# A change to a kernel

A Trainium2 kernel in Tile for eight cores. Each change is traced through the code before it is run; then its result is given, and at the end why.

## The inputs

From the reference program:

~~~python
D_MODEL = 1024
BATCH = 1
SEQ = 1024
DEPTH = 1
GRID_W = 64
CTX_LEN = 256
EPS = 1e-6
SSD_HEADS = 16
SSD_HEAD_DIM = 64
SSD_INNER = SSD_HEADS * SSD_HEAD_DIM
SSD_GROUPS = 2
SSD_HPG = SSD_HEADS // SSD_GROUPS
SSD_STATE = 128
SSD_CONV = 3
SSD_CHUNK = 128
BC_WIDTH = SSD_GROUPS * SSD_STATE
XBC_WIDTH = SSD_INNER + 2 * BC_WIDTH
DA_HEADS = 4
DA_QK_DIM = 64
DA_V_DIM = 2 * DA_QK_DIM
DA_INNER = DA_HEADS * DA_V_DIM
Q_BLOCK = 128
ROPE_BASE = 10000.0
ROPE_AXIS_DIM = DA_QK_DIM // 2
MIX_WIDTH = SSD_INNER + DA_INNER
SPLITS = (SSD_INNER,
          SSD_INNER + XBC_WIDTH,
          SSD_INNER + XBC_WIDTH + 2 * SSD_HEADS,
          SSD_INNER + XBC_WIDTH + 2 * SSD_HEADS + DA_INNER,
          SSD_INNER + XBC_WIDTH + 2 * SSD_HEADS + 2 * DA_INNER)
IN_WIDTH = SPLITS[-1] + DA_INNER
D_FF = 2816
FFN_CONV = 3
kernel_name = 'hybrid_ssd_diffattn_dit_block'
F32 = jnp.float32
_first_inputs = setup_float32
~~~

The reference program's inputs, by name, type and shape, before any split over the cores:

~~~text
x: bfloat16 [1, 1024, 1024]
c: bfloat16 [1, 1024]
ctx: bfloat16 [1, 256, 1024]
c_ctx: bfloat16 [1024]
w_mod: bfloat16 [1, 1024, 6144]
b_mod: bfloat16 [1, 6144]
norm1_g: bfloat16 [1, 1024]
w_in: bfloat16 [1, 1024, 4128]
conv_w: bfloat16 [1, 3, 1536]
conv_b: bfloat16 [1, 1536]
a_log: bfloat16 [1, 2, 16]
dt_bias: bfloat16 [1, 2, 16]
d_skip: bfloat16 [1, 2, 16]
ssd_norm_g: bfloat16 [1, 1024]
lam_q1: bfloat16 [1, 64]
lam_k1: bfloat16 [1, 64]
lam_q2: bfloat16 [1, 64]
lam_k2: bfloat16 [1, 64]
subln_g: bfloat16 [1, 128]
w_out: bfloat16 [1, 1536, 1024]
norm2_g: bfloat16 [1, 1024]
w_up: bfloat16 [1, 1024, 5632]
ffn_conv_w: bfloat16 [1, 3, 2816]
ffn_conv_b: bfloat16 [1, 2816]
w_down: bfloat16 [1, 2816, 1024]
final_g: bfloat16 [1024]
~~~

## The kernel

This version passes the check below. Parts that the changes do not touch are left out, as marked.

~~~python
import numpy as np
import ml_dtypes
import concourse.bass as bass
from concourse import mybir
BF = mybir.dt.bfloat16
F16 = mybir.dt.float16
F32 = mybir.dt.float32
ALU = mybir.AluOpType
ACTF = mybir.ActivationFunctionType
AX = mybir.AxisListType
GROUPS = [list(range(8))]
EPS = 1e-6
KOFF, QOFF, VOFF, AW = 0, 162, 226, 388
XO, BO, CO, SW = 0, 162, 324, 502
def input_shard_spec():
    return {}
def _tables():
    inv = 10000.0 ** (-np.arange(0, 32, 2, dtype=np.float64) / 32)
    tok = np.arange(1024)
    ar = (tok // 64)[:, None] * inv
    ac = (tok % 64)[:, None] * inv
    ang = np.concatenate([ar, ar, ac, ac], -1)
    ang = np.concatenate([ang, ang], -1).T
    cs = np.stack([np.cos(ang), np.sin(ang)], 1).astype(np.float16)
# ... lines 25 to 32 left out
    mats = np.stack([k <= m, k >= m, k > m, k < m, np.ones((128, 128)), k == m, rot], 1).astype(np.float16)
    edge = np.ones((128, 8, 2), np.float16)
# ... lines 35 to 37 left out
def kernel(tc, ins, outs):
    nc = tc.nc
    V, A, G, T = nc.vector, nc.scalar, nc.gpsimd, nc.tensor
    dma = nc.sync.dma_start
    pid = nc.partition_id()
    cs_np, mats_np, edge_np = _tables()
    cs_d = nc.inline_tensor(cs_np, name="rope_cs")
    mats_d = nc.inline_tensor(mats_np, name="mats16")
    edge_d = nc.inline_tensor(edge_np, name="edge16")
    id_d = nc.inline_tensor(np.eye(128).astype(ml_dtypes.bfloat16), name="idbf")
    w_in, w_mod, w_out = ins["w_in"][0], ins["w_mod"][0], ins["w_out"][0]
    w_up, w_down = ins["w_up"][0], ins["w_down"][0]
    from contextlib import ExitStack
    with ExitStack() as st:
        ET = mybir.EngineType
# ... lines 53 to 56 left out
        wp = st.enter_context(tc.sbuf_pool(name="weights", bufs=1))
        def W_(shape=(128, 512), dt=F32, name="pw"):
            return psw.tile(list(shape), dt, name=name, tag="w")
        def S_(shape=(128, 512), dt=F32, name="pz"):
            return pss.tile(list(shape), dt, name=name, tag="s")
        cnt = [0]
        def R_(shape=(128, 512), dt=F32, name="pr8"):
            cnt[0] += 1
            return W_(shape, dt, name) if cnt[0] % 4 == 0 else S_(shape, dt, name)
        def C_(shape, dt, name):
            return cp.tile(list(shape), dt, name=name)
        abst = st.enter_context(ExitStack())
        abp = abst.enter_context(tc.sbuf_pool(name="abp", bufs=1))
        ap_ = abst.enter_context(tc.sbuf_pool(name="attn", bufs=2))
        ast = abst.enter_context(ExitStack())
        sap = ast.enter_context(tc.sbuf_pool(name="stga", bufs=1))
        def B_(shape, dt, name):
            return abp.tile(list(shape), dt, name=name)
        def A_(shape, dt, name, tag=None):
            return sap.tile(list(shape), dt, name=name, tag=tag or name)
        rows1 = A_([125, 128], BF, "rows1")
        rows2 = A_([100, 128], BF, "rows2")
        adma = nc.scalar.dma_start
        gdma = nc.gpsimd.dma_start
        def row(dst, a, n, src, q=dma):
            q(out=dst[a:a + n, :], in_=src.rearrange("(t p) -> t p", p=128))
        hist = []
        def wdma(out, in_, depth=3):
            i_ = dma(out=out, in_=in_)
            if len(hist) >= depth:
                tc.add_manual_dep(i_.ins, hist[-depth].ins.name,
                                  mybir.DependencyInfo(mybir.DependencyClass.Sync, mybir.DependencyReason.DATA), reason="weight pacing")
            hist.append(i_)
            return i_
        def loadw(dst, src, lo, hi, dlo=None, step=256):
            dlo = lo if dlo is None else dlo
            for a in range(lo, hi, step):
                b = min(hi, a + step)
                wdma(dst[:, :, dlo + a - lo:dlo + b - lo], src[:, a:b].rearrange("(t p) d -> p t d", p=128))
        row(rows1, 0, 8, ins["c"][0])
        row(rows1, 8, 8, ins["c_ctx"])
        idb = C_([128, 128], BF, "idb")
        dma(out=idb[:], in_=id_d[:])
        wm1 = A_([128, 8, 256], BF, "wm1")
        adma(out=wm1[:], in_=w_mod[:, bass.ds(pid * 256, 256)].rearrange("(t p) d -> p t d", p=128))
        xa = C_([128, 1024], BF, "xa")
        adma(out=xa[:], in_=ins["x"][0][bass.ds(pid * 128, 128), :])
        xb = A_([36, 1024], BF, "xb")
        adma(out=xb[0:32, :], in_=ins["ctx"][0][bass.ds(pid * 32, 32), :])
        gdma(out=xb[32:33, :], in_=ins["ctx"][0][bass.ds((pid * 32 + 255) % 256, 1), :])
        gdma(out=xb[33:34, :], in_=ins["ctx"][0][bass.ds((pid * 32 + 32) % 256, 1), :])
        gdma(out=xb[34:35, :], in_=ins["x"][0][bass.ds((pid * 128 + 1023) % 1024, 1), :])
        gdma(out=xb[35:36, :], in_=ins["x"][0][bass.ds((pid * 128 + 128) % 1024, 1), :])
        row(rows1, 16, 8, ins["norm1_g"][0])
        row(rows1, 32, 48, ins["b_mod"][0])
        row(rows1, 24, 8, ins["norm2_g"][0])
        row(rows1, 80, 8, ins["ssd_norm_g"][0])
        row(rows1, 88, 36, ins["conv_w"][0].rearrange("j f -> (j f)"))
        row(rows1, 124, 1, ins["subln_g"][0])
        mats = C_([128, 7, 128], F16, "mats")
        dma(out=mats[:], in_=mats_d[:])
        MLE, MGE, MGT, MLT, ONES, ID16, ROT = [mats[:, i, :] for i in range(7)]
        edge = C_([128, 2], F16, "edge")
        gdma(out=edge[:], in_=edge_d[:, bass.ds(pid, 1), :].rearrange("p a b -> p (a b)"))
        cs = C_([128, 2, 128], F16, "cs")
        gdma(out=cs[:], in_=cs_d[:, :, bass.ds(pid * 128, 128)])
        wkqv = wp.tile([128, 8, 1536], BF, name="wkqv", offset=0)
        wxbc = wp.tile([128, 8, 1568], BF, name="wxbc", offset=24576)
        wz = wp.tile([128, 8, 1024], BF, name="wz", offset=49664)
        loadw(wkqv, w_in, 3104, 3616, 512)
        row(rows2, 0, 12, ins["conv_b"][0])
        loadw(wkqv, w_in, 2592, 3104, 0)
        row(rows2, 12, 22, ins["ffn_conv_b"][0])
        row(rows2, 34, 66, ins["ffn_conv_w"][0].rearrange("j f -> (j f)"))
        loadw(wkqv, w_in, 3616, 4128, 1024)
        wdma(wxbc[:, :, 1536:1568], w_in[:, 2560:2592].rearrange("(t p) d -> p t d", p=128))
        loadw(wxbc, w_in, 2048, 2560, 1024)
        loadw(wxbc, w_in, 1024, 2048, 0)
        hp = C_([128, 3, 2, 2], BF, "hp")
        for i, nm in enumerate(("dt_bias", "a_log", "d_skip")):
            gdma(out=hp[:, i, :, :], in_=ins[nm][0][:, bass.ds(pid * 2, 2)].partition_broadcast(128))
        lamv = A_([128, 4, 64], BF, "lamv")
        for i, nm in enumerate(("lam_q1", "lam_k1", "lam_q2", "lam_k2")):
            dma(out=lamv[:, i, :], in_=ins[nm][0].partition_broadcast(128))
        loadw(wz, w_in, 0, 1024)
        wm2 = A_([128, 8, 512], BF, "wm2")
        for i in range(2):
            gdma(out=wm2[:, 4 * i:4 * i + 4, :], in_=w_mod[512 * i:512 * i + 512, bass.ds(2048 + pid * 512, 512)].rearrange("(t p) d -> p t d", p=128))
        fgb = C_([128, 1024], BF, "fgb")
        dma(out=fgb[:], in_=ins["final_g"][:].partition_broadcast(128))
        vt1 = C_([128, 125], F32, "vt1")
        vt2 = C_([128, 100], F32, "vt2")
        p = W_([128, 1024], BF, "pv0")
        T.transpose(p[:, 0:16], rows1[0:16, :], idb[0:16, 0:16])
        cact = C_([128, 16], F16, "cact")
        A.activation(cact[:], p[:, 0:16], ACTF.Silu)
        p = W_(name="pm1")
        for i in range(2):
            for kt in range(8):
                T.matmul(p[:, 2 * i:2 * i + 2], lhsT=wm1[:, kt, 128 * i:128 * i + 128],
                         rhs=cact[:].rearrange("p (v t) -> p t v", v=2)[:, kt, :], start=kt == 0, stop=kt == 7)
        dumS = C_([128, 1], F32, "dumS")
        A.activation(dumS[:], cact[:, 0:1], ACTF.Sqrt, scale=0.0)
        m1 = C_([128, 4], F32, "m1")
        V.tensor_copy(m1[:], p[:, 0:4])
        m1all = C_([128, 8, 4], F32, "m1all")
        def allgather(dst, src, stream=None):
            with tc.collective(replica_groups=GROUPS, shared_outs=[dst], sems=1, stream=stream) as cc:
                n = cc.remote_dma_broadcast_einops(dst, src, remote_sem=cc.sems[0], repeat="R p f -> S p R f")
                cc.wait_inc(cc.sems[0], n, acquire=[dst])
        def alltoall(dst, src, stream=None):
            with tc.collective(replica_groups=GROUPS, shared_outs=[dst], sems=1, stream=stream) as cc:
                n = cc.remote_dma_broadcast_einops(dst, src, remote_sem=cc.sems[0], rearrange="R p S f -> S p R f")
                cc.wait_inc(cc.sems[0], n, acquire=[dst])
        allgather(m1all[:], m1[:])
        p = W_([128, 1024], BF, "pv1")
        T.transpose(p[:, 0:125], rows1[:], idb[0:125, 0:125])
        V.tensor_copy(vt1[:], p[:, 0:125])
        n1g, n2g, bmod = vt1[:, 16:24], vt1[:, 24:32], vt1[:, 32:80]
        ssdg, cw, slg = vt1[:, 80:88], vt1[:, 88:124], vt1[:, 124:125]
        epsc = C_([128, 1], F32, "epsc")
        V.memset(epsc[:], EPS)
        def rms_factor(x_ap, n, P, name):
            junk = cp.tile([P, n], BF, name=name + "_j", tag="junk")
            ss = C_([P, 1], F32, name + "_ss")
            A.activation(junk[:], x_ap, ACTF.Square, accum_out=ss[:])
            return rs_of(ss[:], n, P, name)
        def rs_of(ss, n, P, name):
            sd = C_([P, ss.shape[1]], F32, name + "_sd")
            A.activation(sd[:], ss, ACTF.Sqrt, scale=1.0 / n, bias=epsc[0:P, :])
            rs = C_([P, ss.shape[1]], F32, name + "_rs")
            V.reciprocal(rs[:], sd[:])
            return rs
        ssx = C_([128, 2], F32, "ssx")
        V.memset(ssx[:], 1.0)
        junk0 = cp.tile([128, 1024], BF, name="junk0", tag="junk")
        A.activation(junk0[:], xa[:], ACTF.Square, accum_out=ssx[:, 0:1])
        junk1 = A_([36, 1024], BF, "junk1")
        V.scalar_tensor_tensor(junk1[:], xb[:], 1.0, xb[:], op0=ALU.mult, op1=ALU.mult, accum_out=ssx[0:36, 1:2])
        rx = rs_of(ssx[:], 1024, 128, "rx")
        xha = A_([128, 1024], F16, "xha")
        V.tensor_scalar(xha[:], xa[:], rx[:, 0:1], None, op0=ALU.mult)
        xhb = A_([36, 1024], F16, "xhb")
        V.tensor_scalar(xhb[:], xb[:], rx[0:36, 1:2], None, op0=ALU.mult)
        pta = W_([128, 8, 128], F16, "pta")
        ptb = W_([128, 8, 36], F16, "ptb")
        for kt in range(8):
            T.transpose(pta[:, kt, :], xha[:, 128 * kt:128 * kt + 128], ID16)
        for kt in range(8):
            T.transpose(ptb[:, kt, :], xhb[:, 128 * kt:128 * kt + 128], ID16[0:36, 0:36])
        m1f = m1all[:].rearrange("p r (i v) -> p (r i) v", v=2)
        B1 = C_([128, 8, 2], F32, "B1")
        V.tensor_add(B1[:], m1f[:, 0:8, :], bmod[:, 0:8].unsqueeze(2).to_broadcast([128, 8, 2]))
        A1 = C_([128, 8, 2], F32, "A1")
        V.scalar_tensor_tensor(A1[:], m1f[:, 8:16, :], 1.0, bmod[:, 8:16].unsqueeze(2).to_broadcast([128, 8, 2]),
                               op0=ALU.add, op1=ALU.add)
        V.tensor_mul(A1[:], A1[:], n1g.unsqueeze(2).to_broadcast([128, 8, 2]))
        hT = C_([128, 8, 164], F16, "hT")
        for kt in range(8):
            if kt % 2:
                A.activation(hT[:, kt, 1:129], pta[:, kt, :], ACTF.Identity, scale=A1[:, kt, 0:1], bias=B1[:, kt, 0:1])
            else:
                V.tensor_scalar(hT[:, kt, 1:129], pta[:, kt, :], A1[:, kt, 0:1], B1[:, kt, 0:1], op0=ALU.mult, op1=ALU.add)
        tb = A_([128, 8, 36], F32, "tb")
        V.tensor_mul(tb[:, :, 0:34], ptb[:, :, 0:34], A1[:, :, 1:2].to_broadcast([128, 8, 34]))
        V.tensor_mul(tb[:, :, 34:36], ptb[:, :, 34:36], A1[:, :, 0:1].to_broadcast([128, 8, 2]))
# ... lines 223 to 233 left out
        srx = srxf[:].bitcast(BF)
        def proj(ps, w, col, lo=0, hi=164):
            for kt in range(8):
                T.matmul(ps, lhsT=w[:, kt, col:col + 128], rhs=hT[:, kt, lo:hi], start=kt == 0, stop=kt == 7)
# ... lines 238 to 249 left out
        sinb = cs[:, 1:2, :].to_broadcast([128, 4, 128])
        def rope(raw, nm):
            pr = R_([128, 4, 128], F32, "pr")
            T.matmul(pr[:], lhsT=ROT, rhs=raw, start=True, stop=True)
            t1 = A_([128, 4, 128], F16, "rt1" + nm, tag="rt1")
            V.tensor_mul(t1[:], raw, cosb)
            t2 = A_([128, 4, 128], F16, "rt2" + nm, tag="rt2")
            V.tensor_mul(t2[:], pr[:], sinb)
            return t1, t2
        kv = asend[:].rearrange("p (h j) f -> p h j f", j=2)
        def vproj(g):
            p = R_([128, 2, 164], F32, "pvv")
            for i in range(2):
                proj(p[:, i, :], wkqv, 1024 + 128 * (2 * g + i))
            A.copy(kv[:, 2 * g:2 * g + 2, 0, VOFF:AW], p[:, :, 1:163])
            V.tensor_copy(kv[:, 2 * g:2 * g + 2, 1, VOFF:AW], p[:, :, 1:163])
# ... lines 266 to 279 left out
        wout = wp.tile([128, 12, 1024], BF, name="wout", offset=0)
# ... lines 281 to 284 left out
        for kt in range(8):
            T.matmul(p[:, 0, :], lhsT=hT[:, kt, 1:129], rhs=wxbc[:, kt, 1536:1568], start=kt == 0, stop=kt == 7)
        for kt in range(8):
# ... lines 288 to 290 left out
        with tc.sbuf_pool(name="convp", bufs=4) as cvp:
            def convsilu(g, a3):
                if g < 4:
                    A.activation(ssend[:, 2 * g:2 * g + 2, 0:162], a3[:], ACTF.Silu)
                else:
                    off = BO if g == 4 else CO
                    for i in range(2):
                        A.activation(sg[:, i, 0, off:off + 162], a3[:, i, :], ACTF.Silu)
                        V.tensor_copy(sg[:, i, 1:4, off:off + 162], sg[:, i, 0:1, off:off + 162].to_broadcast([128, 3, 162]))
            prev = None
            for g in (4, 5, 0, 1, 2, 3):
                p = R_([128, 2, 164], F32, "pxb")
                a1 = cvp.tile([128, 2, 162], F32, name="cva")
                a2 = cvp.tile([128, 2, 162], F32, name="cvb")
                a3 = cvp.tile([128, 2, 162], F32, name="cvc")
                for i in range(2):
                    t = 2 * g + i
                    proj(p[:, i, :], wxbc, 128 * t)
                    A.activation(a1[:, i, :], p[:, i, 1:163], ACTF.Identity, scale=cw[:, 12 + t:13 + t], bias=cb[:, t:t + 1])
                for i in range(2):
                    t = 2 * g + i
                    V.scalar_tensor_tensor(a2[:, i, :], p[:, i, 0:162], cw[:, t:t + 1], a1[:, i, :], op0=ALU.mult, op1=ALU.add)
                    V.scalar_tensor_tensor(a3[:, i, :], p[:, i, 2:164], cw[:, 24 + t:25 + t], a2[:, i, :], op0=ALU.mult, op1=ALU.add)
                if prev:
                    convsilu(*prev)
                prev = (g, a3)
            convsilu(*prev)
        alltoall(srxf[:], ssendf[:], stream="ssd")
        zs = C_([128, 1024], BF, "zs")
        for i in range(2):
            p = R_(name="pzz")
            for kt in range(8):
                T.matmul(p[:], lhsT=hT[:, kt, 1:129], rhs=wz[:, kt, 512 * i:512 * i + 512], start=kt == 0, stop=kt == 7)
            A.activation(zs[:, 512 * i:512 * i + 512], p[:], ACTF.Silu)
        p = W_(name="pm2")
        for i in range(4):
            for kt in range(8):
                T.matmul(p[:, i:i + 1], lhsT=wm2[:, kt, 128 * i:128 * i + 128], rhs=cact[:, kt:kt + 1], start=kt == 0, stop=kt == 7)
        m2 = C_([128, 4], F32, "m2")
        V.tensor_copy(m2[:], p[:, 0:4])
        m2all = C_([128, 8, 4], F32, "m2all")
        allgather(m2all[:], m2[:], stream="m2")
        lp = C_([128, 2, 64], F32, "lp")
        V.tensor_mul(lp[:], lamv[:, 0:4:2, :], lamv[:, 1:4:2, :])
        ls = C_([128, 2], F32, "ls")
        V.reduce_sum(ls[:], lp[:], axis=AX.X)
        le = C_([128, 2], F32, "le")
        A.activation(le[:], ls[:], ACTF.Exp)
        nlam = C_([128, 1], F32, "nlam")
        V.scalar_tensor_tensor(nlam[:], le[:, 1:2], -0.2, le[:, 0:1], op0=ALU.add, op1=ALU.subtract)
        osend = B_([128, 8, 64], BF, "osend")
        orx = C_([128, 8, 64], BF, "orx")
        ysend = B_([128, 8, 128], BF, "ysend")
        yrx = C_([128, 8, 128], BF, "yrx")
        vtm = B_([128, 10, 128], F16, "vtm")
        ptv = W_([128, 8, 128], F16, "ptv")
        for c in range(8):
            T.transpose(ptv[:, c, :], arx[:, c, VOFF:VOFF + 128], ID16)
        V.tensor_copy(vtm[:, 0:8, :], ptv[:])
        vcx = B_([128, 8, 32], F16, "vcx")
        G.tensor_copy(vcx[:], arx[:, :, VOFF + 130:VOFF + 162])
        ptv = W_([128, 2, 128], F16, "ptv2")
        for c in range(2):
            T.transpose(ptv[:, c, :], vcx[:, 4 * c:4 * c + 4, :].rearrange("p a b -> p (a b)"), ID16)
        V.tensor_copy(vtm[:, 8:10, :], ptv[:])
        ast.close()
        for i in range(6):
            wdma(wout[:, 2 * i:2 * i + 2, :], w_out[256 * i:256 * i + 256, :].rearrange("(t p) d -> p t d", p=128))
        wgate = wp.tile([128, 8, 2816], BF, name="wgate", offset=24576)
        loadw(wgate, w_up, 2816, 5632, 0)
        qs = B_([128, 8, 64], F16, "qs")
        G.tensor_copy(qs[:], arx[:, :, QOFF:QOFF + 64])
        stt = {}
        def att_s(qt):
            q_ = qs[:, 2 * qt:2 * qt + 2, :].rearrange("p r i -> p (r i)")
            sb = {}
            for b in range(2):
                for c in range(2):
                    sb[c, b] = S_([128, 4, 128], F32, "psl")
                for c in range(2):
                    T.matmul(sb[c, b][:], lhsT=q_[64 * c:64 * c + 64, :],
                             rhs=arx[64 * c:64 * c + 64, 4 * b:4 * b + 4, 0:128], start=True, stop=True)
            for c in range(2):
                sb[c, 2] = S_([128, 256], F32, "psc")
            for c in range(2):
                T.matmul(sb[c, 2][:].rearrange("p (r t) -> p r t", r=8), lhsT=q_[64 * c:64 * c + 64, :],
                         rhs=arx[64 * c:64 * c + 64, :, 130:162], start=True, stop=True)
            fl = {(c, b): sb[c, b][:].rearrange("p a b -> p (a b)") if b < 2 else sb[c, b][:] for c in range(2) for b in range(3)}
            mx = ap_.tile([128, 2, 3], F32, name="mx")
            nm = ap_.tile([128, 2], F32, name="nm")
            for c in range(2):
                for b in range(3):
                    V.reduce_max(mx[:, c, b:b + 1], fl[c, b], axis=AX.X)
                V.reduce_max(nm[:, c:c + 1], mx[:, c, :], axis=AX.X, negate=True)
            stt[qt] = [fl, nm]
        def att_e(qt):
            fl, nm = stt[qt]
            P = ap_.tile([128, 2, 1280], BF, name="P")
            sm = ap_.tile([128, 2, 3], F32, name="sm")
            for c in range(2):
                for b, (lo, n) in enumerate(((0, 512), (512, 512), (1024, 256))):
                    A.activation(P[:, c, lo:lo + n], fl[c, b], ACTF.Exp, bias=nm[:, c:c + 1], accum_out=sm[:, c, b:b + 1])
            stt[qt] = [P, sm]
        def att_d(qt):
            P, sm = stt[qt]
            s2 = ap_.tile([128, 2], F32, name="s2")
            V.reduce_sum(s2[:], sm[:], axis=AX.X)
            V.reciprocal(s2[:], s2[:])
            dg = ap_.tile([128, 2, 128], BF, name="dg")
            V.tensor_scalar(dg[:, 0, :], idb[:], s2[:, 0:1], None, op0=ALU.mult)
            V.tensor_scalar(dg[:, 1, :], idb[:], s2[:, 1:2], nlam[:], op0=ALU.mult, op1=ALU.mult)
            stt[qt] = [P, dg]
        def att_w(qt):
            P, dg = stt[qt]
            wT = ap_.tile([128, 10, 128], BF, name="wT")
            for g, (lo, n) in enumerate(((0, 4), (4, 4), (8, 2))):
                pt = W_([128, 4, 128], F32, "pwt")
                for i in range(n):
                    for c in range(2):
                        T.matmul(pt[:, i, :], lhsT=P[:, c, 128 * (lo + i):128 * (lo + i) + 128], rhs=dg[:, c, :],
                                 start=c == 0, stop=c == 1)
                if g == 1:
                    V.tensor_copy(wT[:, lo:lo + n, :], pt[:, 0:n, :])
                else:
                    A.copy(wT[:, lo:lo + n, :], pt[:, 0:n, :])
            po = W_([128, 128], F32, "po")
            for kt in range(10):
                T.matmul(po[:], lhsT=vtm[:, kt, :], rhs=wT[:, kt, :], start=kt == 0, stop=kt == 9)
            V.tensor_copy(osend[:, 2 * qt:2 * qt + 2, :], po[:].rearrange("p (r i) -> p r i", r=2))
        sst = abst.enter_context(ExitStack())
        ssp = sst.enter_context(tc.sbuf_pool(name="ssdw", bufs=1, reuse_waits="tile"))
        sp_ = sst.enter_context(tc.sbuf_pool(name="ssd", bufs=3, reuse_waits="tile"))
        def D_(shape, dt, name, tag=None, bufs=None):
            kw = {} if bufs is None else dict(bufs=bufs)
            return ssp.tile(list(shape), dt, name=name, tag=tag or name, **kw)
# ... lines 426 to 435 left out
        wst = D_([128, 2, 10, 2], F32, "wst")
# ... lines 437 to 439 left out
        xst = D_([128, 2, 20, 64], BF, "xst")
        xdt = D_([128, 2, 16, 64], BF, "xdt")
        dsk = D_([128, 2], F32, "dsk")
        xdk = D_([128, 8, 2, 64], BF, "xdk")
        H = D_([128, 2, 10, 2, 64], BF, "H")
        rDs = {}
        for hf in range(2):
            for d in range(2):
                rDs[d, hf] = D_([128, 8, 128], F16, "rD%d%d" % (d, hf))
        xf = xtm[:].rearrange("p c h e -> p (c h) e")
        def bch(i):
            return hpf[:, i, :, :].unsqueeze(2).to_broadcast([128, 2, 10, 2])
        def ssd_const():
            V.tensor_copy(hpf[:], hp[:])
            A.activation(aexp[:], hpf[:, 1, :, :], ACTF.Exp)
            V.tensor_scalar(aexp[:], aexp[:], -1.0, None, op0=ALU.mult)
            V.tensor_add(dsk[:], hpf[:, 2, 0, :], hpf[:, 2, 1, :])
        def ssd_dt():
            V.tensor_copy(dta[:, :, 2:10, :].rearrange("p d c h -> p c d h"), srf[:, :, 243:247].rearrange("p c (d h) -> p c d h", d=2))
            for k in range(4):
                V.tensor_copy(dta[32 * k:32 * k + 32, :, 0:2, :].rearrange("p d c h -> p c d h"),
                              srf[0:32, k:8:4, 247:251].rearrange("p c (d h) -> p c d h", d=2))
            V.tensor_add(dta[:], dta[:], bch(0))
            V.scalar_tensor_tensor(nab[:], dta[:], -1.0, dta[:], op0=ALU.mult, op1=ALU.min)
            A.activation(nab[:], nab[:], ACTF.Exp)
            A.activation(nab[:], nab[:], ACTF.Ln, bias=1.0)
            V.scalar_tensor_tensor(dta[:], dta[:], 0.0, nab[:], op0=ALU.max, op1=ALU.add)
            V.tensor_mul(daf[:], dta[:], aexp[:].unsqueeze(2).to_broadcast([128, 2, 10, 2]))
            V.tensor_scalar(da[:], daf[:], -60000.0, None, op0=ALU.max)
            pac = W_([128, 2, 2, 20], F32, "pac")
            dav = da[:].rearrange("p d c h -> p d (c h)")
            T.matmul(pac[:, 0, 0, :], lhsT=MLE, rhs=dav[:, 0, :], start=True, stop=True)
            T.matmul(pac[:, 0, 1, :], lhsT=MGE, rhs=dav[:, 1, :], start=True, stop=True)
            T.matmul(pac[:, 1, :, :], lhsT=ONES, rhs=dav, start=True, stop=True)
            V.tensor_copy(acs[:], pac[:, 0, :, :])
            wsv = wst[:].rearrange("p d c h -> p d (c h)")
            V.tensor_sub(wsv, pac[:, 1, :, :], acs[:])
            A.activation(wsv, wsv, ACTF.Exp)
            A.activation(dec[:].rearrange("p d c h -> p d (c h)"), pac[:, 1, :, :], ACTF.Exp)
            A.activation(eoff[:].rearrange("p d c h -> p d (c h)"), pac[:, 0, :, :], ACTF.Exp)
            V.tensor_mul(wst[:], wst[:], dta[:])
            for hf in range(2):
                for d in range(2):
                    m_ = (MLE, MGE)[d]
                    G.tensor_mul(rDs[d, hf][:], m_.unsqueeze(1).to_broadcast([128, 8, 128]),
                                 da[:, d, 2 + 4 * hf:6 + 4 * hf, :].rearrange("p c h -> p (c h)").unsqueeze(2).to_broadcast([128, 8, 128]))
        def ssd_tr(which):
            dst, off = ((xtm, XO), (btm, BO))[which]
            G.tensor_copy(xcx[:, which, :, :], srx[:, :, off + 130:off + 162])
            pt = W_([128, 8, 128], BF, "ptx")
            for c in range(8):
                T.transpose(pt[:, c, :], srx[:, c, off:off + 128], idb[:])
            d_ = dst[:].rearrange("p c a b -> p c (a b)") if which == 0 else dst[:]
            A.copy(d_[:, 2:10, :], pt[:])
            pt = W_([128, 2, 128], BF, "ptx2")
            for c in range(2):
                T.transpose(pt[:, c, :], xcx[:, which, 4 * c:4 * c + 4, :].rearrange("p a b -> p (a b)"), idb[:])
            V.tensor_copy(d_[:, 0:2, :], pt[:])
        def ssd_xst(d):
            V.tensor_mul(xst[:, d, :, :], xf, wst[:, d, :, :].rearrange("p c h -> p (c h)").unsqueeze(2).to_broadcast([128, 20, 64]))
        def ssd_xdt():
            for d in range(2):
                G.tensor_mul(xdt[:, d, :, :], xf[:, 4:20, :],
                             dta[:, d, 2:10, :].rearrange("p c h -> p (c h)").unsqueeze(2).to_broadcast([128, 16, 64]))
            for h in range(2):
                V.tensor_scalar(xdk[:, :, h, :], xtm[:, 2:10, h, :], dsk[:, h:h + 1], None, op0=ALU.mult)
        order = [list(range(10)), [1, 0] + list(range(9, 1, -1))]
        def ssd_rec(i):
            pst = W_([128, 2, 128], F32, "pst")
            for d in range(2):
                c = order[d][i]
                T.matmul(pst[:, d, :], lhsT=btm[:, c, :], rhs=xst[:, d, 2 * c:2 * c + 2, :].rearrange("p h e -> p (h e)"),
                         start=True, stop=True)
            for d in range(2):
                c = order[d][i]
                if i == 0:
                    V.tensor_copy(H[:, d, 1, :, :].rearrange("p h e -> p (h e)"), pst[:, d, :])
                    continue
                for h in range(2):
                    V.scalar_tensor_tensor(H[:, d, i + 1, h, :], H[:, d, i, h, :], dec[:, d, c, h:h + 1], pst[:, d, 64 * h:64 * h + 64],
                                           op0=ALU.mult, op1=ALU.add)
        def ch1(lc):
            CT = srx[:, lc, CO:CO + 128]
            psc = S_([128, 128], F32, "psco")
            T.matmul(psc[:], lhsT=srx[:, lc, BO:BO + 128], rhs=CT, start=True, stop=True)
            pD = S_([128, 2, 2, 128], F32, "pD")
            T.matmul(pD[:, 0, :, :], lhsT=MGT, rhs=rDs[0, lc // 4][:, 2 * (lc % 4):2 * (lc % 4) + 2, :], start=True, stop=True)
            T.matmul(pD[:, 1, :, :], lhsT=MLT, rhs=rDs[1, lc // 4][:, 2 * (lc % 4):2 * (lc % 4) + 2, :], start=True, stop=True)
            scm = sp_.tile([128, 2, 128], BF, name="scm")
            V.tensor_mul(scm[:], psc[:].unsqueeze(1).to_broadcast([128, 2, 128]), mats[:, 0:2, :])
            eD = sp_.tile([128, 2, 2, 128], BF, name="eD")
            A.activation(eD[:], pD[:], ACTF.Exp)
            wt = sp_.tile([128, 2, 2, 128], BF, name="wt")
            V.tensor_mul(wt[:], eD[:], scm[:].unsqueeze(2).to_broadcast([128, 2, 2, 128]))
            return wt
        def ch2(lc, wt):
            c = lc + 2
            CT = srx[:, lc, CO:CO + 128]
            pof = S_([128, 2, 2, 64], F32, "pof")
            for d in range(2):
                i = order[d].index(c)
                T.matmul(pof[:, d, :, :], lhsT=CT, rhs=H[:, d, i, :, :], start=True, stop=True)
            yo = sp_.tile([128, 2, 2, 64], BF, name="yo")
            V.tensor_mul(yo[:], pof[:], eoff[:, :, c, :].unsqueeze(3).to_broadcast([128, 2, 2, 64]))
            py = W_([128, 2, 64], F32, "py")
            pyv = py[:].rearrange("p h e -> p (h e)")
            T.matmul(pyv, lhsT=idb[:], rhs=xdk[:, lc, :, :], start=True, stop=False)
            for d in range(2):
                for h in range(2):
                    T.matmul(py[:, h, :], lhsT=wt[:, d, h, :], rhs=xdt[:, d, 2 * lc + h, :], start=False, stop=False)
            for d in range(2):
                T.matmul(pyv, lhsT=idb[:], rhs=yo[:, d, :, :], start=False, stop=d == 1)
            A.copy(ysend[:, lc, :], pyv)
        att_s(0)
        att_e(0)
        att_s(1)
        att_d(0)
        ssd_const()
        att_e(1)
        att_w(0)
        att_s(2)
        att_d(1)
        ssd_dt()
        att_e(2)
        att_w(1)
        ssd_tr(0)
        ssd_tr(1)
        att_s(3)
        att_d(2)
        ssd_xst(0)
        ssd_xst(1)
        att_e(3)
        ssd_xdt()
        att_w(2)
        for i in range(4):
            ssd_rec(i)
        att_d(3)
        att_w(3)
        alltoall(orx[:], osend[:])
        for i in range(4, 9):
            ssd_rec(i)
        seq = [0, 7, 1, 6, 2, 5, 3, 4]
        wts = [ch1(0), ch1(7)]
        for i in range(8):
            if i + 2 < 8:
                wts.append(ch1(seq[i + 2]))
            ch2(seq[i], wts[i])
        alltoall(yrx[:], ysend[:], stream="ssd")
        md2 = C_([128, 32], F32, "md2")
        V.tensor_add(md2[:], m2all[:].rearrange("p r i -> p (r i)"), bmod[:, 16:48])
        A2 = C_([128, 8], F32, "A2")
        V.scalar_tensor_tensor(A2[:], md2[:, 16:24], 1.0, n2g, op0=ALU.add, op1=ALU.mult)
        B2 = md2[:, 8:16]
        md2b = C_([128, 32], BF, "md2b")
        V.tensor_copy(md2b[:], md2[:])
        gb = []
        for gi, lo in ((0, 0), (1, 24)):
            gt = C_([128, 1024], F32, "gate%d" % gi)
            for half in range(2):
                p = W_(name="pgb")
                for i in range(4):
                    T.matmul(p[:, 128 * i:128 * i + 128], lhsT=md2b[:, lo + 4 * half + i:lo + 4 * half + i + 1].to_broadcast([128, 128]),
                             rhs=idb[:], start=True, stop=True)
                A.copy(gt[:, 512 * half:512 * half + 512], p[:])
            gb.append(gt)
        gate1, gate2 = gb
        abst.close()
        wvp = st.enter_context(tc.sbuf_pool(name="wvp", bufs=1, reuse_waits="tile"))
        wval = wvp.tile([128, 8, 2816], BF, name="wval")
        loadw(wval, w_up, 0, 2816)
        ccp = st.enter_context(tc.sbuf_pool(name="ccp", bufs=1, reuse_waits="tile"))
        def E_(shape, dt, name, tag=None):
            return ccp.tile(list(shape), dt, name=name, tag=tag or name)
        of = orx[:].rearrange("p r i -> p (r i)")
        osq = E_([128, 512], BF, "osq")
        A.activation(osq[:], of, ACTF.Square)
        onesb = E_([128, 128], BF, "onesb")
        V.memset(onesb[:], 1.0)
        pss_ = W_([128, 4], F32, name="pssq")
        for h in range(4):
            T.matmul(pss_[:, h:h + 1], lhsT=osq[:, 128 * h:128 * h + 128], rhs=onesb[:, 0:1], start=True, stop=True)
# ... lines 621 to 657 left out
        for kt in range(8):
            T.transpose(pt2[:, kt, :], xh2[:, 128 * kt:128 * kt + 128], idb[:])
        h2 = E_([128, 8, 130], BF, "h2")
        for kt in range(8):
# ... lines 662 to 676 left out
        for g in range(6):
            n = min(4, 22 - 4 * g)
            p = R_([128, 4, 128], F32, "pval")
            for i in range(n):
                t = 4 * g + i
                for kt in range(8):
                    T.matmul(p[:, i, :], lhsT=wval[:, kt, 128 * t:128 * t + 128], rhs=h2[:, kt, 1:129], start=kt == 0, stop=kt == 7)
            A.copy(val[:, 4 * g:4 * g + n, :], p[:, 0:n, :])
        wdp = st.enter_context(tc.sbuf_pool(name="wdp", bufs=8))
        pdn = [S_(name="pdn") for _ in range(2)]
        aT = val
        def down(t):
            wd = wdp.tile([128, 1024], BF, name="wd")
            dma(out=wd[:], in_=w_down[128 * t:128 * t + 128, :])
            for half in range(2):
                T.matmul(pdn[half][:], lhsT=aT[:, t, :], rhs=wd[:, 512 * half:512 * half + 512], start=t == 0, stop=t == 21)
        with tc.sbuf_pool(name="ffn", bufs=3) as fp:
            for t in range(22):
                p = R_([128, 130], F32, "pgt")
                for kt in range(8):
                    T.matmul(p[:], lhsT=wgate[:, kt, 128 * t:128 * t + 128], rhs=h2[:, kt, :], start=kt == 0, stop=kt == 7)
                a1 = fp.tile([128, 128], F32, name="fa")
                A.activation(a1[:], p[:, 1:129], ACTF.Identity, scale=fcw[:, 22 + t:23 + t], bias=fcb[:, t:t + 1])
                a2 = fp.tile([128, 128], F32, name="fb")
                V.scalar_tensor_tensor(a2[:], p[:, 0:128], fcw[:, t:t + 1], a1[:], op0=ALU.mult, op1=ALU.add)
                a3 = fp.tile([128, 128], F32, name="fc")
                V.scalar_tensor_tensor(a3[:], p[:, 2:130], fcw[:, 44 + t:45 + t], a2[:], op0=ALU.mult, op1=ALU.add)
                a4 = fp.tile([128, 128], BF, name="fd")
                A.activation(a4[:], a3[:], ACTF.Silu)
                G.tensor_mul(aT[:, t, :], a4[:], val[:, t, :])
                if t >= 2:
# ... lines 708 to 718 left out
        fall = wp.tile([128, 8, 1024], BF, name="fall", offset=0)
# ... lines 720 to 723 left out
~~~

## The check

Each version is built for the chip and then run in the instruction-level simulator with its race detector on. The run must end, and the outputs must be finite and agree with the reference within bounds. A version can fail by a data race, a semaphore race, a deadlock, NaN or inf, wrong values, a read of memory that it has not written, or a refusal by the build. The simulator fills memory that was never written with NaN and refuses most reads of bytes that still belong to an earlier tile. Tile gives a tile its slot at its first write; tiles of one tag take their slots in the order in which the code first writes them, while other ready work may be reordered; a deadlock over slots is found when the kernel is built.

## Change 1, to the kernel above

~~~diff
--- before.py
+++ after.py
@@ -77,7 +77,6 @@
         rows1 = A_([125, 128], BF, "rows1")
         rows2 = A_([100, 128], BF, "rows2")
         adma = nc.scalar.dma_start
-        gdma = nc.gpsimd.dma_start
         def row(dst, a, n, src, q=dma):
             q(out=dst[a:a + n, :], in_=src.rearrange("(t p) -> t p", p=128))
         hist = []
@@ -96,36 +95,36 @@
         row(rows1, 0, 8, ins["c"][0])
         row(rows1, 8, 8, ins["c_ctx"])
         idb = C_([128, 128], BF, "idb")
-        dma(out=idb[:], in_=id_d[:])
+        adma(out=idb[:], in_=id_d[:])
         wm1 = A_([128, 8, 256], BF, "wm1")
-        adma(out=wm1[:], in_=w_mod[:, bass.ds(pid * 256, 256)].rearrange("(t p) d -> p t d", p=128))
+        dma(out=wm1[:], in_=w_mod[:, bass.ds(pid * 256, 256)].rearrange("(t p) d -> p t d", p=128))
         xa = C_([128, 1024], BF, "xa")
-        adma(out=xa[:], in_=ins["x"][0][bass.ds(pid * 128, 128), :])
+        dma(out=xa[:], in_=ins["x"][0][bass.ds(pid * 128, 128), :])
         xb = A_([36, 1024], BF, "xb")
-        adma(out=xb[0:32, :], in_=ins["ctx"][0][bass.ds(pid * 32, 32), :])
-        gdma(out=xb[32:33, :], in_=ins["ctx"][0][bass.ds((pid * 32 + 255) % 256, 1), :])
-        gdma(out=xb[33:34, :], in_=ins["ctx"][0][bass.ds((pid * 32 + 32) % 256, 1), :])
-        gdma(out=xb[34:35, :], in_=ins["x"][0][bass.ds((pid * 128 + 1023) % 1024, 1), :])
-        gdma(out=xb[35:36, :], in_=ins["x"][0][bass.ds((pid * 128 + 128) % 1024, 1), :])
-        row(rows1, 16, 8, ins["norm1_g"][0])
-        row(rows1, 32, 48, ins["b_mod"][0])
-        row(rows1, 24, 8, ins["norm2_g"][0])
-        row(rows1, 80, 8, ins["ssd_norm_g"][0])
-        row(rows1, 88, 36, ins["conv_w"][0].rearrange("j f -> (j f)"))
-        row(rows1, 124, 1, ins["subln_g"][0])
+        dma(out=xb[0:32, :], in_=ins["ctx"][0][bass.ds(pid * 32, 32), :])
+        dma(out=xb[32:33, :], in_=ins["ctx"][0][bass.ds((pid * 32 + 255) % 256, 1), :])
+        dma(out=xb[33:34, :], in_=ins["ctx"][0][bass.ds((pid * 32 + 32) % 256, 1), :])
+        dma(out=xb[34:35, :], in_=ins["x"][0][bass.ds((pid * 128 + 1023) % 1024, 1), :])
+        dma(out=xb[35:36, :], in_=ins["x"][0][bass.ds((pid * 128 + 128) % 1024, 1), :])
         mats = C_([128, 7, 128], F16, "mats")
-        dma(out=mats[:], in_=mats_d[:])
+        adma(out=mats[:], in_=mats_d[:])
         MLE, MGE, MGT, MLT, ONES, ID16, ROT = [mats[:, i, :] for i in range(7)]
-        edge = C_([128, 2], F16, "edge")
-        gdma(out=edge[:], in_=edge_d[:, bass.ds(pid, 1), :].rearrange("p a b -> p (a b)"))
-        cs = C_([128, 2, 128], F16, "cs")
-        gdma(out=cs[:], in_=cs_d[:, :, bass.ds(pid * 128, 128)])
+        row(rows1, 16, 8, ins["norm1_g"][0], adma)
+        row(rows1, 32, 48, ins["b_mod"][0], adma)
+        row(rows1, 24, 8, ins["norm2_g"][0], adma)
+        row(rows1, 80, 8, ins["ssd_norm_g"][0], adma)
+        row(rows1, 88, 36, ins["conv_w"][0].rearrange("j f -> (j f)"), adma)
+        row(rows1, 124, 1, ins["subln_g"][0], adma)
         wkqv = wp.tile([128, 8, 1536], BF, name="wkqv", offset=0)
         wxbc = wp.tile([128, 8, 1568], BF, name="wxbc", offset=24576)
         wz = wp.tile([128, 8, 1024], BF, name="wz", offset=49664)
         loadw(wkqv, w_in, 3104, 3616, 512)
+        edge = C_([128, 2], F16, "edge")
+        dma(out=edge[:], in_=edge_d[:, bass.ds(pid, 1), :].rearrange("p a b -> p (a b)"))
+        loadw(wkqv, w_in, 2592, 3104, 0)
+        cs = C_([128, 2, 128], F16, "cs")
+        dma(out=cs[:], in_=cs_d[:, :, bass.ds(pid * 128, 128)])
         row(rows2, 0, 12, ins["conv_b"][0])
-        loadw(wkqv, w_in, 2592, 3104, 0)
         row(rows2, 12, 22, ins["ffn_conv_b"][0])
         row(rows2, 34, 66, ins["ffn_conv_w"][0].rearrange("j f -> (j f)"))
         loadw(wkqv, w_in, 3616, 4128, 1024)
@@ -134,16 +133,20 @@
         loadw(wxbc, w_in, 1024, 2048, 0)
         hp = C_([128, 3, 2, 2], BF, "hp")
         for i, nm in enumerate(("dt_bias", "a_log", "d_skip")):
-            gdma(out=hp[:, i, :, :], in_=ins[nm][0][:, bass.ds(pid * 2, 2)].partition_broadcast(128))
+            dma(out=hp[:, i, :, :], in_=ins[nm][0][:, bass.ds(pid * 2, 2)].partition_broadcast(128))
         lamv = A_([128, 4, 64], BF, "lamv")
         for i, nm in enumerate(("lam_q1", "lam_k1", "lam_q2", "lam_k2")):
             dma(out=lamv[:, i, :], in_=ins[nm][0].partition_broadcast(128))
         loadw(wz, w_in, 0, 1024)
         wm2 = A_([128, 8, 512], BF, "wm2")
         for i in range(2):
-            gdma(out=wm2[:, 4 * i:4 * i + 4, :], in_=w_mod[512 * i:512 * i + 512, bass.ds(2048 + pid * 512, 512)].rearrange("(t p) d -> p t d", p=128))
+            wdma(wm2[:, 4 * i:4 * i + 4, :], w_mod[512 * i:512 * i + 512, bass.ds(2048 + pid * 512, 512)].rearrange("(t p) d -> p t d", p=128))
         fgb = C_([128, 1024], BF, "fgb")
         dma(out=fgb[:], in_=ins["final_g"][:].partition_broadcast(128))
+        epsc = C_([128, 1], F32, "epsc")
+        V.memset(epsc[:], EPS)
+        ssx = C_([128, 2], F32, "ssx")
+        V.memset(ssx[:], 1.0)
         vt1 = C_([128, 125], F32, "vt1")
         vt2 = C_([128, 100], F32, "vt2")
         p = W_([128, 1024], BF, "pv0")
@@ -174,8 +177,6 @@
         V.tensor_copy(vt1[:], p[:, 0:125])
         n1g, n2g, bmod = vt1[:, 16:24], vt1[:, 24:32], vt1[:, 32:80]
         ssdg, cw, slg = vt1[:, 80:88], vt1[:, 88:124], vt1[:, 124:125]
-        epsc = C_([128, 1], F32, "epsc")
-        V.memset(epsc[:], EPS)
         def rms_factor(x_ap, n, P, name):
             junk = cp.tile([P, n], BF, name=name + "_j", tag="junk")
             ss = C_([P, 1], F32, name + "_ss")
@@ -187,8 +188,6 @@
             rs = C_([P, ss.shape[1]], F32, name + "_rs")
             V.reciprocal(rs[:], sd[:])
             return rs
-        ssx = C_([128, 2], F32, "ssx")
-        V.memset(ssx[:], 1.0)
         junk0 = cp.tile([128, 1024], BF, name="junk0", tag="junk")
         A.activation(junk0[:], xa[:], ACTF.Square, accum_out=ssx[:, 0:1])
         junk1 = A_([36, 1024], BF, "junk1")
@@ -204,6 +203,9 @@
             T.transpose(pta[:, kt, :], xha[:, 128 * kt:128 * kt + 128], ID16)
         for kt in range(8):
             T.transpose(ptb[:, kt, :], xhb[:, 128 * kt:128 * kt + 128], ID16[0:36, 0:36])
+        pwm = S_([128, 128], F32, "pwarm")
+        for _ in range(24):
+            T.matmul(pwm[:], lhsT=idb[:], rhs=idb[:], start=True, stop=True)
         m1f = m1all[:].rearrange("p r (i v) -> p (r i) v", v=2)
         B1 = C_([128, 8, 2], F32, "B1")
         V.tensor_add(B1[:], m1f[:, 0:8, :], bmod[:, 0:8].unsqueeze(2).to_broadcast([128, 8, 2]))
@@ -316,28 +318,31 @@
                 prev = (g, a3)
             convsilu(*prev)
         alltoall(srxf[:], ssendf[:], stream="ssd")
+        zr = C_([128, 1024], BF, "zr")
         zs = C_([128, 1024], BF, "zs")
-        for i in range(2):
-            p = R_(name="pzz")
+        m2 = C_([128, 4], F32, "m2")
+        m2all = C_([128, 8, 4], F32, "m2all")
+        def zproj(i):
+            p = W_(name="pzz")
             for kt in range(8):
                 T.matmul(p[:], lhsT=hT[:, kt, 1:129], rhs=wz[:, kt, 512 * i:512 * i + 512], start=kt == 0, stop=kt == 7)
-            A.activation(zs[:, 512 * i:512 * i + 512], p[:], ACTF.Silu)
-        p = W_(name="pm2")
-        for i in range(4):
-            for kt in range(8):
-                T.matmul(p[:, i:i + 1], lhsT=wm2[:, kt, 128 * i:128 * i + 128], rhs=cact[:, kt:kt + 1], start=kt == 0, stop=kt == 7)
-        m2 = C_([128, 4], F32, "m2")
-        V.tensor_copy(m2[:], p[:, 0:4])
-        m2all = C_([128, 8, 4], F32, "m2all")
-        allgather(m2all[:], m2[:], stream="m2")
+            A.copy(zr[:, 512 * i:512 * i + 512], p[:])
+        def mod2():
+            p = W_(name="pm2")
+            for i in range(4):
+                for kt in range(8):
+                    T.matmul(p[:, i:i + 1], lhsT=wm2[:, kt, 128 * i:128 * i + 128], rhs=cact[:, kt:kt + 1], start=kt == 0, stop=kt == 7)
+            V.tensor_copy(m2[:], p[:, 0:4])
+            allgather(m2all[:], m2[:], stream="m2")
         lp = C_([128, 2, 64], F32, "lp")
         V.tensor_mul(lp[:], lamv[:, 0:4:2, :], lamv[:, 1:4:2, :])
         ls = C_([128, 2], F32, "ls")
         V.reduce_sum(ls[:], lp[:], axis=AX.X)
         le = C_([128, 2], F32, "le")
-        A.activation(le[:], ls[:], ACTF.Exp)
         nlam = C_([128, 1], F32, "nlam")
-        V.scalar_tensor_tensor(nlam[:], le[:, 1:2], -0.2, le[:, 0:1], op0=ALU.add, op1=ALU.subtract)
+        def lam_exp():
+            A.activation(le[:], ls[:], ACTF.Exp)
+            V.scalar_tensor_tensor(nlam[:], le[:, 1:2], -0.2, le[:, 0:1], op0=ALU.add, op1=ALU.subtract)
         osend = B_([128, 8, 64], BF, "osend")
         orx = C_([128, 8, 64], BF, "orx")
         ysend = B_([128, 8, 128], BF, "ysend")
@@ -353,11 +358,12 @@
         for c in range(2):
             T.transpose(ptv[:, c, :], vcx[:, 4 * c:4 * c + 4, :].rearrange("p a b -> p (a b)"), ID16)
         V.tensor_copy(vtm[:, 8:10, :], ptv[:])
-        ast.close()
         for i in range(6):
             wdma(wout[:, 2 * i:2 * i + 2, :], w_out[256 * i:256 * i + 256, :].rearrange("(t p) d -> p t d", p=128))
-        wgate = wp.tile([128, 8, 2816], BF, name="wgate", offset=24576)
-        loadw(wgate, w_up, 2816, 5632, 0)
+        wgA = wp.tile([128, 8, 1408], BF, name="wgA", offset=24576)
+        wgB = wp.tile([128, 8, 1408], BF, name="wgB", offset=47104)
+        loadw(wgA, w_up, 2816, 4224, 0)
+        loadw(wgB, w_up, 4224, 5632, 0)
         qs = B_([128, 8, 64], F16, "qs")
         G.tensor_copy(qs[:], arx[:, :, QOFF:QOFF + 64])
         stt = {}
@@ -478,7 +484,7 @@
             A.activation(dec[:].rearrange("p d c h -> p d (c h)"), pac[:, 1, :, :], ACTF.Exp)
             A.activation(eoff[:].rearrange("p d c h -> p d (c h)"), pac[:, 0, :, :], ACTF.Exp)
             V.tensor_mul(wst[:], wst[:], dta[:])
-            for hf in range(2):
+            for hf in (0, 1):
                 for d in range(2):
                     m_ = (MLE, MGE)[d]
                     G.tensor_mul(rDs[d, hf][:], m_.unsqueeze(1).to_broadcast([128, 8, 128]),
@@ -496,7 +502,7 @@
                 T.transpose(pt[:, c, :], xcx[:, which, 4 * c:4 * c + 4, :].rearrange("p a b -> p (a b)"), idb[:])
             V.tensor_copy(d_[:, 0:2, :], pt[:])
         def ssd_xst(d):
-            V.tensor_mul(xst[:, d, :, :], xf, wst[:, d, :, :].rearrange("p c h -> p (c h)").unsqueeze(2).to_broadcast([128, 20, 64]))
+            (G if d else V).tensor_mul(xst[:, d, :, :], xf, wst[:, d, :, :].rearrange("p c h -> p (c h)").unsqueeze(2).to_broadcast([128, 20, 64]))
         def ssd_xdt():
             for d in range(2):
                 G.tensor_mul(xdt[:, d, :, :], xf[:, 4:20, :],
@@ -518,72 +524,96 @@
                 for h in range(2):
                     V.scalar_tensor_tensor(H[:, d, i + 1, h, :], H[:, d, i, h, :], dec[:, d, c, h:h + 1], pst[:, d, 64 * h:64 * h + 64],
                                            op0=ALU.mult, op1=ALU.add)
-        def ch1(lc):
+        negm = D_([128, 2, 2, 128], F16, "negm")
+        def ssd_mask():
+            for d in range(2):
+                G.tensor_scalar(negm[:, d, :, :], mats[:, 2 + d, :].unsqueeze(1).to_broadcast([128, 2, 128]),
+                                -60000.0, None, op0=ALU.mult)
+        ch = {}
+        def chA(lc):
             CT = srx[:, lc, CO:CO + 128]
             psc = S_([128, 128], F32, "psco")
             T.matmul(psc[:], lhsT=srx[:, lc, BO:BO + 128], rhs=CT, start=True, stop=True)
             pD = S_([128, 2, 2, 128], F32, "pD")
-            T.matmul(pD[:, 0, :, :], lhsT=MGT, rhs=rDs[0, lc // 4][:, 2 * (lc % 4):2 * (lc % 4) + 2, :], start=True, stop=True)
-            T.matmul(pD[:, 1, :, :], lhsT=MLT, rhs=rDs[1, lc // 4][:, 2 * (lc % 4):2 * (lc % 4) + 2, :], start=True, stop=True)
-            scm = sp_.tile([128, 2, 128], BF, name="scm")
-            V.tensor_mul(scm[:], psc[:].unsqueeze(1).to_broadcast([128, 2, 128]), mats[:, 0:2, :])
-            eD = sp_.tile([128, 2, 2, 128], BF, name="eD")
-            A.activation(eD[:], pD[:], ACTF.Exp)
-            wt = sp_.tile([128, 2, 2, 128], BF, name="wt")
-            V.tensor_mul(wt[:], eD[:], scm[:].unsqueeze(2).to_broadcast([128, 2, 2, 128]))
-            return wt
-        def ch2(lc, wt):
+            T.matmul(pD[:], lhsT=ID16, rhs=negm[:], start=True, stop=False)
+            T.matmul(pD[:, 0, :, :], lhsT=MGT, rhs=rDs[0, lc // 4][:, 2 * (lc % 4):2 * (lc % 4) + 2, :], start=False, stop=False)
+            T.matmul(pD[:, 1, :, :], lhsT=MLT, rhs=rDs[1, lc // 4][:, 2 * (lc % 4):2 * (lc % 4) + 2, :], start=False, stop=True)
+            eD = sp_.tile([128, 4, 128], BF, name="eD")
+            A.activation(eD[:], pD[:].rearrange("p d h l -> p (d h) l"), ACTF.Exp)
+            scb = sp_.tile([128, 128], BF, name="scb")
+            A.copy(scb[:], psc[:])
+            ch[lc] = [eD, scb]
+        def chB(lc):
+            eD, scb = ch[lc]
+            wt = sp_.tile([128, 4, 128], BF, name="wt")
+            V.tensor_mul(wt[:], eD[:], scb[:].unsqueeze(1).to_broadcast([128, 4, 128]))
+            CT = srx[:, lc, CO:CO + 128]
             c = lc + 2
-            CT = srx[:, lc, CO:CO + 128]
-            pof = S_([128, 2, 2, 64], F32, "pof")
+            pof = W_([128, 2, 2, 64], F32, "pof")
             for d in range(2):
                 i = order[d].index(c)
                 T.matmul(pof[:, d, :, :], lhsT=CT, rhs=H[:, d, i, :, :], start=True, stop=True)
             yo = sp_.tile([128, 2, 2, 64], BF, name="yo")
             V.tensor_mul(yo[:], pof[:], eoff[:, :, c, :].unsqueeze(3).to_broadcast([128, 2, 2, 64]))
+            ch[lc] = [wt, yo]
+        def chC(lc):
+            wt, yo = ch[lc]
             py = W_([128, 2, 64], F32, "py")
             pyv = py[:].rearrange("p h e -> p (h e)")
             T.matmul(pyv, lhsT=idb[:], rhs=xdk[:, lc, :, :], start=True, stop=False)
             for d in range(2):
                 for h in range(2):
-                    T.matmul(py[:, h, :], lhsT=wt[:, d, h, :], rhs=xdt[:, d, 2 * lc + h, :], start=False, stop=False)
+                    T.matmul(py[:, h, :], lhsT=wt[:, 2 * d + h, :], rhs=xdt[:, d, 2 * lc + h, :], start=False, stop=False)
             for d in range(2):
                 T.matmul(pyv, lhsT=idb[:], rhs=yo[:, d, :, :], start=False, stop=d == 1)
             A.copy(ysend[:, lc, :], pyv)
+        lam_exp()
+        ssd_mask()
+        ssd_const()
         att_s(0)
         att_e(0)
         att_s(1)
         att_d(0)
-        ssd_const()
         att_e(1)
         att_w(0)
         att_s(2)
         att_d(1)
+        att_e(2)
         ssd_dt()
-        att_e(2)
-        att_w(1)
+        zproj(0)
         ssd_tr(0)
         ssd_tr(1)
+        ssd_xst(0)
+        ssd_xst(1)
+        ssd_xdt()
+        att_w(1)
         att_s(3)
         att_d(2)
-        ssd_xst(0)
-        ssd_xst(1)
+        ssd_rec(0)
+        ssd_rec(1)
         att_e(3)
-        ssd_xdt()
         att_w(2)
-        for i in range(4):
-            ssd_rec(i)
+        ssd_rec(2)
+        ssd_rec(3)
+        zproj(1)
+        ssd_rec(4)
         att_d(3)
+        ssd_rec(5)
         att_w(3)
         alltoall(orx[:], osend[:])
-        for i in range(4, 9):
+        mod2()
+        seq = [3, 4, 2, 5, 1, 6, 0, 7]
+        chA(seq[0])
+        chA(seq[1])
+        for i in range(6, 9):
             ssd_rec(i)
-        seq = [0, 7, 1, 6, 2, 5, 3, 4]
-        wts = [ch1(0), ch1(7)]
+        chB(seq[0])
         for i in range(8):
             if i + 2 < 8:
-                wts.append(ch1(seq[i + 2]))
-            ch2(seq[i], wts[i])
+                chA(seq[i + 2])
+            if i + 1 < 8:
+                chB(seq[i + 1])
+            chC(seq[i])
         alltoall(yrx[:], ysend[:], stream="ssd")
         md2 = C_([128, 32], F32, "md2")
         V.tensor_add(md2[:], m2all[:].rearrange("p r i -> p (r i)"), bmod[:, 16:48])
@@ -603,6 +633,7 @@
                 A.copy(gt[:, 512 * half:512 * half + 512], p[:])
             gb.append(gt)
         gate1, gate2 = gb
+        A.activation(zs[:], zr[:], ACTF.Silu)
         abst.close()
         wvp = st.enter_context(tc.sbuf_pool(name="wvp", bufs=1, reuse_waits="tile"))
         wval = wvp.tile([128, 8, 2816], BF, name="wval")
@@ -694,7 +725,7 @@
             for t in range(22):
                 p = R_([128, 130], F32, "pgt")
                 for kt in range(8):
-                    T.matmul(p[:], lhsT=wgate[:, kt, 128 * t:128 * t + 128], rhs=h2[:, kt, :], start=kt == 0, stop=kt == 7)
+                    T.matmul(p[:], lhsT=(wgA if t < 11 else wgB)[:, kt, 128 * (t % 11):128 * (t % 11) + 128], rhs=h2[:, kt, :], start=kt == 0, stop=kt == 7)
                 a1 = fp.tile([128, 128], F32, name="fa")
                 A.activation(a1[:], p[:, 1:129], ACTF.Identity, scale=fcw[:, 22 + t:23 + t], bias=fcb[:, t:t + 1])
                 a2 = fp.tile([128, 128], F32, name="fb")
~~~

### Trace

1. The diff, in order.
   - `gdma` goes; loads move between `dma` and `adma`. Touched: `idb`, `wm1`, `xa`, `xb`, `mats`, `rows1`, `edge`, `cs`, `hp`, and `wm2` (now through `wdma`).
   - `epsc` and `ssx` are set earlier.
   - `pwarm`: one S tile, 24 matmuls.
   - `zr` is new. `zproj`, `mod2` and `lam_exp` become functions. `zproj` takes W instead of `R_`.
   - `ast.close()` goes. `wgate` becomes `wgA` (24576) and `wgB` (47104).
   - `ssd_xst(1)` moves to GpSimd. `negm` and `ssd_mask` are new.
   - `ch1`/`ch2` become `chA`/`chB`/`chC`. The schedule is reordered, `seq` changes, and `zs` is made at the end.
   - The gate matmul selects `wgA` or `wgB`.

2. DMA moves. Each moved load keeps equal dtypes: BF into BF, F16 tables into F16. For direct DMAs the Trainium skill's DMA page ties only casts and accumulation to GpSimd, so SP and ACT can take these plain copies. `row(..., adma)` binds `q`. `wm2` is filled in halves 0:4 and 4:8, each before `mod2` reads it. Any use of `gdma` or `wgate` inside left-out lines cannot be seen; no printed use remains.

3. Early constants. `V.memset(ssx[:], 1.0)` still precedes both `accum_out` writes, and `epsc` still precedes `rs_of`. Closed.

4. `pwarm`. It writes [128,128] fp32 from `idb`, each matmul with `start=True`, and nothing reads it. TensorE writes complete in order, and the slot is released after the last matmul. `idb` has been loaded by then.

5. PSUM slots. `R_` takes W on every fourth call. Moving two `pzz` calls to `W_` shifts the later phase of that count. `att_s` writes six S tiles (four `psl`, two `psc`) before the next `att_e`, as before. Does the new order ask for S while six are held? `att_s(1)` follows `att_e(0)`, `att_s(2)` follows `att_e(1)`, `att_s(3)` follows `att_e(2)`, and `chA(3)` follows `att_e(3)`. Each set has its exponentials earlier in the code. W tiles (`pac`, `pzz`, `ptx`, `pst`, `pwt`, `po`, `pm2`, `pof`, `py`) are each evacuated by a line just after their matmuls. No cycle.

6. `ap_` with two buffers. The third `P` (`att_e(2)`) needs `P` 0 free, and `att_w(0)` stands earlier. The fourth needs `att_w(1)`, which stands before `att_e(3)`. `dg` 2 (`att_d(2)`) follows `att_w(0)`; `dg` 3 follows `att_w(1)`. `nlam` comes from `lam_exp()`, first in the list, before `att_d(0)`.

7. Weight overlap. `wz` occupies 49664 to 66048. `wgB` occupies 47104 to 47104+22528 = 69632. Its loads are written before `zproj(0)` and `zproj(1)`, which read `wz`. Does `wgB` overwrite `wz`, or does the build find a cycle? `wgB` gets its slot at its first write, which must follow the release of `wz`, and that release depends on all its readers, both `zproj` calls included. For a cycle, `zproj(1)` would have to need something behind that load. It needs `hT`, `wz` and a W slot; earlier W users need attention and SSD tiles, none loaded by SP after `wgB`. The pacing edges run from older to newer weight loads: `wgB` on `wgA`, later `wval` on `wgB`. The load is delayed until z is done. `wgA` ends at 47104, inside dead `wxbc`, so it need not wait for z.

8. Gate columns. `loadw(wgA, w_up, 2816, 4224, 0)` runs a = 2816, 3072, ..., 4096; the last piece is 128 wide, ending at column 1408. t=0 reads 0:128 of `wgA`, t=10 reads 1280:1408, t=11 reads 0:128 of `wgB`, and t=21 ends at 1408. Correct.

9. Life of `stga`. `mod2` reads `wm2` after the attention, so the pool must stay open. `ast` was entered on `abst`, so `abst.close()` closes `sst`, then `ast`, `ap_` and `abp`, in stack order, before `wvp` opens.

10. Space in the SSD phase, bytes per partition: weights 69632; printed `cp` about 28800 with `zr` and both gates; `abp` 7168; `attn` about 16600; printed `stga` 24704; `ssdw` about 32900, part of it inferred from use; `ssd` 3*(1024+256+1024+512) = 8448. That is about 188300 against roughly 212992. `asend`, `arx`, `ssendf` and `srxf` would add up to 28480 if all four are separate, which could exceed the limit. Their allocations, tags and pools are left out, so the total cannot be formed. This stays the one open risk, of kind H.

11. The mask. `mats[:, 2]` is k > m, so `negm` d=0 is -60000 where partition > column, the complement of the old factor `mats[:, 0]` (k <= m). d=1 uses k < m against k >= m. -60000 fits fp16. The identity matmul copies it into all 512 columns, one 2 KiB bank. Where unmasked it adds zero; where masked exp gives 0, so the product with `scb` is 0, as before.

12. Accumulation. `pD[:]` with `start=True` clears and writes the whole bank; the halves then follow with `start=False` and add onto set bits. The d=0 half has no `stop=True` of its own. The Trainium skill's PSUM page says `last_mm` has no observable effect on hardware, so there the sum is complete; the last matmul into this bank has `stop=True`.

13. `negm` and `xst(1)` on GpSimd read and write only SBUF, which is legal. `xst(1)` follows `ssd_tr` and `ssd_dt`, which write `xtm` and `wst`.

14. Recurrence. The calls cover i = 0,1 / 2,3 / 4 / 5 / 6..8, nine in all. `chB(3)`: c=5, H index 5 for d=0, and `order[1].index(5)` = 6. Last, `chB(7)`: c=9, indices 9 and 2. H[9] is written by `ssd_rec(8)`, before the first `chB`.

15. `sp_` with three buffers. At i=0: `chA(2)`, `chB(4)`, `chC(3)`. At most three `eD` and two `wt` or `yo` are live. At i=6 no `chA`, `chB(7)`, `chC(0)`; at i=7 only `chC(7)`. `wt[:, 2*d+h]` matches "(d h)".

16. Collectives. `mod2` sends on stream "m2" after the `orx` exchange, in the same order on all cores. `md2` reads `m2all` after its `wait_inc`. `zs` is written from both halves of `zr` before the final part; the extra bf16 rounding is small.

17. Weighing. The riskiest new access is the `wgB` load over `wz`; it is closed by the slot rule and by `zproj` not depending on anything behind that load. No certain fault appears in the printed lines. The residual doubt is SBUF space with `stga` held open. A pass is expected.

Verdict before the run: it passes the check (chance of passing: 68 in 100).

### Result

The version was refused by the build.

~~~text
ValueError: Not enough space for pool "ssd" with 8.25 kb per partition, max_allocated=0 in MemoryType.SB. There was 1.3125 kb per partition left
Pool allocated at kernel.py:428
~~~

## Trying a fix

Step 10 left this space risk open: "ssd" needs 8.25 KB, 1.3125 KB is left, so 7104 bytes are missing. `stga` stays open only for 8192-byte `wm2`. Moving `wm2` to `abp` lets `ast.close()` return, freeing at least 16512 bytes and keeping `mod2` late.

~~~diff
--- before.py
+++ after.py
@@ -139,5 +139,5 @@
             dma(out=lamv[:, i, :], in_=ins[nm][0].partition_broadcast(128))
         loadw(wz, w_in, 0, 1024)
-        wm2 = A_([128, 8, 512], BF, "wm2")
+        wm2 = B_([128, 8, 512], BF, "wm2")
         for i in range(2):
             wdma(wm2[:, 4 * i:4 * i + 4, :], w_mod[512 * i:512 * i + 512, bass.ds(2048 + pid * 512, 512)].rearrange("(t p) d -> p t d", p=128))
@@ -359,4 +359,5 @@
             T.transpose(ptv[:, c, :], vcx[:, 4 * c:4 * c + 4, :].rearrange("p a b -> p (a b)"), ID16)
         V.tensor_copy(vtm[:, 8:10, :], ptv[:])
+        ast.close()
         for i in range(6):
             wdma(wout[:, 2 * i:2 * i + 2, :], w_out[256 * i:256 * i + 256, :].rearrange("(t p) d -> p t d", p=128))
~~~

With `wm2` outside `stga`, at least 17856 bytes are left before "ssd" takes 8448. The early total is unchanged, because the same 8192 bytes only change pools, and `abp` closes before `wvp` opens. All printed `stga` uses precede the restored close, and later SSD tiles wait for the tiles on their bytes. The remaining risk is a fault of the new schedule that the refusal hid: a slot deadlock, or a race. Chance of passing: 77 in 100.

The patched version passed the check.

The run confirms that "ssd" and every later pool fit once `ast.close()` stands before the SSD pools, and no fault of the new schedule was hidden behind the refusal. It does not measure the margin, and the patched version was not run on a chip. The patch cures the fault and keeps `mod2` late. It gives up only holding the other `stga` tiles through the SSD phase, where no printed line reads them. That no left-out line needs one of them after the close is not printed; only the pass bears it out.

## Why change 1 failed

The rule is that every SBUF pool still open when another SBUF pool is opened adds its bytes per partition to the total that must fit. It comes from the build, which gives a pool only the space that the open pools leave.

Before the change, `ast.close()` stood after `V.tensor_copy(vtm[:, 8:10, :], ptv[:])`. The whole of `stga` was given back before `ssdw` and `ssd` opened, and `wm2` had already been read by then. That early close was what made room for the SSD tiles.

On a chip. The build refuses this version, so no program exists and nothing reaches a chip.

The trace in hindsight. Step 10 named the right fault but did not decide on it. It saw `stga` held open, put the printed sum at "about 188300 against roughly 212992", noted up to 28480 bytes more, and then wrote "the total cannot be formed". An exact total was not needed to see the danger.

The deleted close was a difference. 24704 printed bytes that used to be gone before `ssdw` and `ssd` opened now stayed, and `zr` (2048) and `negm` (1024) were added, against 768 bytes saved in `ssd` (9216 before, 8448 after). Nothing printed showed the passing kernel to have that much to spare, and the sum left 24692 bytes for four unlisted tiles that the step itself sized at up to 28480. That pointed to refusal, though the exact margin rests on unprinted tiles.

Step 9 is true of the code as written, since `wm2` sits in `stga` and `mod2` reads it late, but "the pool must stay open" passed over the choice of pool: only that one tile had to live on, as the patched version shows. Step 17 rightly kept space as the residual doubt, but its "A pass is expected" was wrong: it weighed that doubt too lightly. The `wgB` load, which it called the riskiest new access, was no fault: the patched version passed with that load unchanged.

To carry over. When a change deletes or delays an SBUF pool's close so that one tile can be read later, add the whole pool's bytes to the total at every SBUF pool opened between the old close and the new one, and compare that with what the change frees, even if the full total is not known.
